# A change to a kernel

A Trainium2 kernel in raw Bass. Each change is traced through the code before it is run; then its result is given, and at the end why.

## The inputs

From the reference program:

~~~python
D_MODEL = 2048
BATCH = 1
SEQ = 512
DEPTH = 1
DEC_BATCH = 8
DEC_SEQ = 4
PAST_LEN = 2048
PAGE_SIZE = 128
D_MIX = D_MODEL
N_GROUPS = 4
D_GROUP = D_MIX // N_GROUPS
HEAD_DIM = 64
N_HEADS_FOX = D_GROUP // HEAD_DIM
N_HEADS_SB = D_GROUP // HEAD_DIM
POOL_WINDOWS = (2, 4, 8, 16)
POOL_MAX = max(POOL_WINDOWS)
POOL_CH = D_GROUP // len(POOL_WINDOWS)
CONV_W = 4
LRU_BLOCKS = 8
LRU_BLOCK_DIM = D_GROUP // LRU_BLOCKS
LRU_C = 8.0
D_FF = 4 * D_MODEL
D_IN = 9 * D_GROUP + N_HEADS_FOX
QBLOCK = 128
FORGET_BIAS = 2.0
EPS = 1e-6
kernel_name = 'hybrid_pool_rglru_fox_stickbreak_step'
~~~

The reference program's inputs, by name, type and shape:

~~~text
x_prompt: float32 [1, 512, 2048]
x_sample: float32 [8, 4, 2048]
cache_fox_kv: float32 [1, 160, 128, 2, 8, 64]
cache_fox_logf: float32 [1, 160, 128, 8]
cache_sb_kv: float32 [1, 160, 128, 2, 8, 64]
state_pool: float32 [1, 8, 15, 512]
state_conv: float32 [1, 8, 3, 512]
state_lru: float32 [1, 8, 512]
page_table: int32 [8, 16]
norm1_g: float32 [1, 2048]
w_in: float32 [1, 2048, 4616]
pool_w: float32 [1, 4, 128, 128]
pool_scale: float32 [1, 512]
conv_w: float32 [1, 4, 512]
conv_b: float32 [1, 512]
lru_wa: float32 [1, 8, 64, 64]
lru_ba: float32 [1, 512]
lru_wx: float32 [1, 8, 64, 64]
lru_bx: float32 [1, 512]
lru_lambda: float32 [1, 512]
fox_bf: float32 [1, 8]
fox_q_g: float32 [1, 64]
fox_k_g: float32 [1, 64]
out_g: float32 [1, 2048]
w_out: float32 [1, 2048, 2048]
norm2_g: float32 [1, 2048]
w_up: float32 [1, 2048, 8192]
w_down: float32 [1, 8192, 2048]
~~~

## The kernel

This version passes the check below. Parts that the changes do not touch are left out, as marked.

~~~python
from contextlib import ExitStack
import numpy as np
import concourse.bass as bass
from concourse import mybir
F32 = mybir.dt.float32
F32R = mybir.dt.float32r
I32 = mybir.dt.int32
ALU = mybir.AluOpType
ACT = mybir.ActivationFunctionType
AX_X = mybir.AxisListType.X
P = 128
D_MODEL, D_GROUP, D_FF = 2048, 512, 8192
SEQ, DEC_BATCH, DEC_SEQ = 512, 8, 4
NEW = DEC_BATCH * DEC_SEQ
TOK = SEQ + NEW
HALF = TOK // 2
# ... lines 17 to 19 left out
PAGE, PAST = 128, 2048
PAGES = PAST // PAGE
POOL_PAGES = 160
HEADS, HEAD_DIM = 8, 64
# ... lines 24 to 37 left out
UP_UNITS, DOWN_UNITS, ROW_PAIRS = 32, 48, 8
UNITS_MLP = UP_UNITS + DOWN_UNITS
HID_SLOTS, RING, RAW = 7, 4, 6
def window(s):
    return 2 * s // 3, 2 * (s + ROW_PAIRS) // 3
HID_LOADS = window(DOWN_UNITS - 1)[1]
FIRST_TILES = window(0)[1]
def user_of(i):
    return max(s for s in range(DOWN_UNITS) if window(s)[0] <= i)
A11, A12, A21, A22 = range(4)
P1, P2, P6, P5, P7, P4, P3 = range(7)
RUN = []
for _v in range(UNITS_MLP):
    RUN += [(_v, P1), (_v - 1, P3)] if _v not in (0, UP_UNITS) else [(_v - 1, P3)] * (_v > 0) + [(_v, P1)]
    RUN += [(_v, _o) for _o in (P2, P6, P5, P7, P4)]
RUN.append((UNITS_MLP - 1, P3))
X_HIGH_AT, X_LOW_AT = {0: P7, 1: P4, 2: P3}, {1: P7, 2: P4, 3: P3}
AT = {_x: _n for _n, _x in enumerate(RUN)}
def depth(v):
    if v < UP_UNITS:
        return D_MODEL // 256
    k0, k1 = window(v - UP_UNITS)
    return k1 - k0
# ... lines 61 to 67 left out
_W = [("norm1", 16), ("norm2", 16), ("out_g", 16), ("pool_scale", 4), ("conv_w", 16), ("conv_b", 4),
      ("ba", 4), ("bx", 4), ("lam", 4), ("fox_q", 1), ("fox_k", 1), ("fox_b", 1), ("head_row", 1)]
PARAM, _at = {}, 0
for _name, _n in _W:
    PARAM[_name] = _at
    _at += _n
N_PARAM = _at
_K = [("ident", P), ("ones", P), ("same_head", P), ("diagonal", P + 1),
      ("two_rows", HEADS), ("pool_rec", GT * POOL_MAX), ("before", P), ("sum_rows", HEADS), ("minus_one", 1)]
CONST, _at = {}, 0
for _name, _n in _K:
    CONST[_name] = _at
    _at += _n
N_CONST = _at
_D = [("fox_new", DEC_BATCH * NEW), ("sb_new", DEC_BATCH * NEW), ("own_head", D_GROUP), ("spread", P),
      ("after", P), ("same_row", P), ("query", DEC_SEQ)]
DCONST, _at = {}, 0
for _name, _n in _D:
    DCONST[_name] = _at
    _at += _n
N_DCONST = _at
# ... lines 89 to 95 stand in the diff
    A_RAW = A_CONST + 8192 + 4096 + 2176
    A_PROJ = A_RAW + 6 * CHUNK * 4
    SLOT = GT * TOK * 4
    A_ACT = A_PROJ + IN_GROUPS * SLOT
    A_END = 229344
    def at(name, shape, dt, offset):
        return nc.alloc_sbuf_tensor_at(name, shape, dt, offset=offset)
    class Region:
        def __init__(self, start, end):
            self.next, self.end = start, end
        def take(self, name, shape, dt=F32):
            size = int(np.prod(shape[1:])) * 4
            t = at(name, shape, dt, self.next)
            self.next += (size + 31) // 32 * 32
            assert self.next <= self.end, (name, self.next, self.end)
            return t
    r = Region(A_CONST, A_CONST + 8192)
    const = r.take("const", [P, N_CONST])
    par = r.take("par", [P, N_PARAM])
    logit = r.take("logit", [HEADS, TOK])
    derived = r.take("derived", [P, 24])
# ... lines 117 to 205 left out
    r = Region(A_PROJ + 8 * SLOT, A_ACT)
    n2_tmp = [r.take(f"n2_tmp{i}", [P, TOK]) for i in range(4)]
    r = Region(A_CONST + 8192, A_RAW)
    sum_tmp = [r.take(f"sum_tmp{i}", [P, TOK]) for i in range(2)]
    HALF_K = KT // 2
    A_N2 = A_PROJ + 8 * SLOT
    A_RES = A_PROJ + 4 * SLOT
    A_LINES = A_N2 + 8192
    A_XOP0 = A_LINES + 3 * HALF * 4
    XOP = 2 * HALF_K * HALF * 4
    A_UP_RAW = A_XOP0 + 2 * XOP
    A_UP_SUM = A_UP_RAW + RAW * 4096
    A_RING = BASE + XOP
    A_XOP6 = A_RING + 3 * 8192
    A_XOP = [A_XOP0, A_XOP0 + XOP, A_PROJ, A_PROJ + XOP, BASE, A_RES, A_XOP6]
    A_HID = A_RES + XOP
    assert A_UP_SUM + 2 * 4096 <= A_END
    x_op = [at(f"x_op{o}", [P, 2, HALF_K, HALF], F32R, A_XOP[o]) for o in range(7)]
    x_dif = {o: at(f"x_dif{o}", [P, HALF_K, HALF], F32, A_XOP[o] + XOP // 2) for o in (P6, P5, P7, P4)}
    up_raw = [at(f"up_raw{i}", [P, 1024], F32, A_UP_RAW + 4096 * i) for i in range(RAW)]
    up_sum = [at(f"up_sum{i}", [P, 1024], F32, A_UP_SUM + 4096 * i) for i in range(2)]
# ... lines 227 to 238 stand in the diff
    down_raw = [at(f"down_raw{i}", [P, 768], F32, DOWN_AT[x]) for i, x in enumerate((5, 0, 3, 4, 6, 7, 1, 2))]
    down_sum = [at(f"down_sum{i}", [P, 768], F32, A_UP_RAW + 3072 * (RAW + i)) for i in range(2)]
    down_ring = [at(f"down_ring{i}", [P, 2, 768], F32R, (A_RING + 6144 * i) if i < RING - 1 else A_N2) for i in range(RING)]
    A_ROWS = A_UP_RAW + 3072 * (RAW + 2)
    A_PAIR = [A_XOP0 + 2 * HID, A_PROJ + 2 * HID, A_ROWS, A_ROWS + 16 * HALF]
    A_PAIR += [A_RES + HID + 16 * HALF * j for j in range(4)]
    assert A_PAIR[3] + 16 * HALF <= A_END and A_PAIR[7] + 16 * HALF <= A_HID + 14 * HALF * 4
    rows = [at(f"rows{j}", [P, 4, HALF], F32, A_PAIR[j]) for j in range(ROW_PAIRS)]
    bank = ctx.enter_context(nc.psum_tensor("bank", [P, 8, 512], F32))
    spare = bank[:, 6:8, 0:HALF]
    def halves(x):
        return x.rearrange("p (h t) -> p h t", h=2)
    def high_of(row):
        return halves(row[:, 0:2 * SPAN])[:, :, 0:HALF]
    def low_a(row):
        return halves(row[:, 0:2 * SPAN])[:, :, HALF:SPAN]
    def low_b(row):
        return halves(row[:, 2 * SPAN:])
    gate_rows = proj[:, U_POOL, GT - 1]
    def turn_bank(n):
        return 4 + (n + 2) % 4
# ... lines 260 to 372 left out
    d_max = sem("d_max")
# ... lines 374 to 381 left out
    d_total = sem("d_total")
# ... lines 383 to 388 left out
    d_y = sem("d_y")
    x_joined = sem("x_joined")
    res_stored = [sem(f"res_stored{i}") for i in range(2)]
    hid_stored = sem("hid_stored")
    rows_loaded = [sem(f"rows_loaded{i}") for i in range(2)]
    first_in = [sem(f"first_in{o}") for o in range(7)]
    class After:
        def __init__(self, s, left):
            self.s, self.left = s, left
        def at(self, n):
            return self.s, self.left + n
    xr_in = [After(s, n) for s, n in zip(wo_loaded + v_first, (16 * KT // 2, 16 * KT // 2, 64, 64))]
    part_in = [After(s, n) for s, n in ((small_in, 5 * 16), (table_in, 16), (signs_in, 16), (early_outs, 4 * 16))]
    raw_in = [After(s, n) for s, n in zip(x_loaded + k_loaded[:2] + w_piece_in[:2], 4 * [16] + 2 * [1024] + 2 * [16])]
    hid_loaded = [After(s, n) for s, n in zip(v_loaded + k_loaded[2:] + [lf_gather], (1024, 1024, 960, 960, 1024, 1024, 144))]
    x_normed, x_mixed, product_done = After(d_shift, 16), After(d_weight, 16), After(d_pt, 16)
    x_op_high, x_op_low = After(f_score, 32), After(s_score, 32)
    s1_made, s2_made, s3_made, s4_made = (After(s, 32) for s in (f_max, f_exp, f_prob, s_prob))
    op_high, op_low = After(f_pt, 32), After(s_pt, 32)
    line_copied, combined = After(f_av, 32), After(s_av, 32)
# ... lines 409 to 415 stand in the diff
        def __init__(self, eng, s):
            self.eng, self.s, self.n = eng, s, 0
        def then(self, ins):
            ins.then_inc(self.s, 1)
            self.n += 1
            return self.n
        def wait(self, n=None):
            self.eng.wait_ge(self.s, self.n if n is None else n)
    ENGINES = 5
    def end_stage(eng, n):
        eng.sem_inc(stage_end, 1)
        eng.wait_ge(stage_end, ENGINES * n)
    def load_chunk(sp, c0, i=0, step=0):
        if not (c0 < 2 and step == 0):
            sp.wait_ge(w_low, c0 - 1 + step * i)
        sp.dma_start(w_raw[c0 % 2][:], weights[bass.ds(c0 - 1 + step * i, 1)].rearrange("a p n -> (a p) n")
                     ).then_inc(w_loaded[c0 % 2], 16)
    def high_part(act, c0, i=0, step=0):
        act.wait_ge(w_loaded[c0 % 2], 16 * (c0 // 2 + 1) + 8 * step * i)
        if c0 == 2 and step == 0:
# ... lines 436 to 438 left out
        nc.scalar.activation(w_hi[c0 % 2][:], w_raw[c0 % 2][:], ACT.Copy).then_inc(w_high, 1)
# ... lines 440 to 447 left out
    def low_part(dve, c0, i=0, step=0):
        dve.wait_ge(w_high, c0 + 1 + step * i)
        nc.vector.tensor_tensor(w_lo[c0 % 2][:], w_raw[c0 % 2][:], w_hi[c0 % 2][:].bitcast(F32),
                                ALU.subtract).then_inc(w_low, 1)
    def products(base, hi, lo, row, begin, end):
        spans = [(0, 0, SPAN), (1, SPAN, SPAN), (2, 2 * SPAN, 2 * THIRD)]
        def high():
            for b, t, n in spans:
                ins = nc.tensor.matmul(bank[:, base + b, 0:n], hi, row[:, t:t + n], start=begin, stop=end)
            return ins
        def low():
            for b, t, _ in spans[:2]:
                ins = nc.tensor.matmul(bank[:, base + b, 0:HALF], lo, row[:, t:t + HALF], start=False, stop=False)
            return ins
        if begin:
            high()
            return low()
        low()
# ... lines 466 to 519 left out
    def copy_extra(act, out, n, done, rows=P):
        act.wait_ge(strips, done)
        b = tile_of(n)
        nc.scalar.activation(out[:, :, 0:EXTRA], bank[0:rows, b:b + 2, HALF:SPAN], ACT.Copy)
        nc.scalar.activation(out[:, :, EXTRA:], halves(bank[0:rows, b + 2, 0:2 * THIRD]), ACT.Copy).then_inc(extra, 1)
# ... lines 525 to 528 left out
    def low_parts(row, src, s):
        x, hi = halves(src), high_of(row).bitcast(F32)
        nc.vector.tensor_tensor(low_a(row), x[:, :, 0:EXTRA], hi[:, :, 0:EXTRA], ALU.subtract)
        nc.vector.tensor_tensor(low_b(row), x[:, :, EXTRA:], hi[:, :, EXTRA:], ALU.subtract).then_inc(s, 1)
    def gained_low(row, src, gain, s):
        x, hi = halves(src), high_of(row).bitcast(F32)
        nc.vector.scalar_tensor_tensor(out=low_a(row), in0=x[:, :, 0:EXTRA], scalar=gain, in1=hi[:, :, 0:EXTRA],
                                       op0=ALU.mult, op1=ALU.subtract)
        nc.vector.scalar_tensor_tensor(out=low_b(row), in0=x[:, :, EXTRA:], scalar=gain, in1=hi[:, :, EXTRA:],
                                       op0=ALU.mult, op1=ALU.subtract).then_inc(s, 1)
    def square_tile(act, src, t, tmp, k0, t0):
        if t >= t0 + 2:
            act.wait_ge(summed, k0 + t - 1)
        elif t0 > 0:
            act.wait_ge(y_low, k0 + t - 1)
        nc.scalar.activation(tmp[t % 2][:], src, ACT.Square).then_inc(squares, 1)
# ... lines 545 to 554 left out
    def group_norm_act(act, own):
        act.wait_ge(d_comb, 2 * DEC_BATCH)
        root(act, own, group_root(0)[:], J_Y, GT)
        for t in range(2 * GT):
# ... lines 559 to 562 left out
            nc.scalar.activation(high_of(y_row(t)), halves(n2_tmp[t % 2][:]), ACT.Copy).then_inc(y_high, 1)
    def sum_square(dve, t, tmp, total, k0, t0):
        dve.wait_ge(squares, k0 + t + 1)
        if t == t0:
            nc.vector.tensor_copy(total[:], tmp[t % 2][:]).then_inc(summed, 1)
        else:
            dve.wait_ge(summed, k0 + t)
            nc.vector.tensor_tensor(total[:], total[:], tmp[t % 2][:], ALU.add).then_inc(summed, 1)
    def group_norm_dve(dve, early_copy):
        def low(t):
            dve.wait_ge(y_high, t + 1)
            low_parts(y_row(t), n2_tmp[t % 2][:], y_low)
        for t in range(2 * GT):
# ... lines 576 to 580 left out
            if t >= 1:
                low(t - 1)
            if t == 2:
                early_copy(LATE[1])
        low(2 * GT - 1)
# ... lines 586 to 623 left out
        before = len(range(i, 4 * UP_UNITS, RAW)) if i < RAW else 0
        return i, 16 * (before + (v - UP_UNITS) // 2 + 1)
    def raw(v, block_):
        i, _ = piece_slot(v, block_)
        return (up_raw if v < UP_UNITS else down_raw)[i][:, 0:P * depth(v)]
    def sums(v, i):
        return (up_sum if v < UP_UNITS else down_sum)[i][:, 0:P * depth(v)]
    def factor(v, o):
        return {P1: raw(v, A11), P2: raw(v, A12), P6: sums(v, 1), P5: sums(v, 0), P7: raw(v, A21), P4: raw(v, A22),
                P3: sums(v, 1)}[o]
    def part_of(n, i):
        u = RUN[n][0]
        return (ring if u < UP_UNITS else down_ring)[n % RING][:, i, 0:P * depth(u)]
    def freed(m):
        v, b = divmod(m, 4)
        return {A11: s3_made.at(v + 1) if v else op_low.at(1), A12: s4_made.at(v + 1), A21: op_low.at(AT.get((v, P7), 0) + 1),
                A22: op_low.at(AT.get((v, P4), 0) + 1)}[b]
    block = ctx.enter_context(nc.Block())
    @block.sync
    def _(sp):
# ... lines 644 to 669 left out
        for c in range(2, C_OUT):
# ... lines 671 to 691 left out
            if c == 24:
                sp.wait_ge(new_lf, 1)
                sp.wait_ge(lf_rows, 1)
                for b in range(DEC_BATCH):
                    r0 = ROWS * (b % 4) + ROWS - HEADS
                    k0 = 4 * PAGE + DEC_SEQ * b
                    sp.dma_start(decay[r0:r0 + HEADS, b // 4, k0:k0 + DEC_SEQ],
# ... lines 699 to 779 left out
        before = {0: (LAST_UP + 1, LAST_UP + 2), 1: (LAST_UP + 4,), 2: (LAST_UP,), 3: (LAST_UP + 1,),
                  6: (LAST_UP + 4, LAST_UP + 5), 7: (LAST_UP + 5, LAST_UP)}
        for v in range(UNITS_MLP):
            for b in (A11, A12, A21, A22) if v < UP_UNITS else (A21, A22, A11, A12) if v < UP_UNITS + 2 else (A11, A21, A12, A22):
# ... lines 784 to 787 left out
                elif v >= UP_UNITS and i in before:
                    for x in before[i]:
                        sp.wait_ge(*freed(x))
                elif v >= UP_UNITS:
                    sp.wait_ge(*product_done.at(AT[UP_UNITS - 1, P4] + 1))
                elif m >= RAW:
                    sp.wait_ge(*freed(m - RAW))
                if v < UP_UNITS:
                    src = w_up[v, b]
                else:
                    k0, k1 = window(v - UP_UNITS)
                    src = w_down[(v - UP_UNITS) % ROW_PAIRS, b][:, P * k0:P * k1]
# ... lines 800 to 807 left out
    def _(pool):
# ... lines 809 to 825 left out
        for g in range(GT):
# ... lines 827 to 856 left out
            nc.gpsimd.tensor_tensor(d[:], d[:], u, ALU.subtract).then_inc(pool_diff, 1)
# ... lines 858 to 866 left out
        def load_values(u):
# ... lines 868 to 877 left out
            for c in range(4) if u else (0, 1):
# ... lines 879 to 881 left out
                elif c == 0:
                    pool.wait_ge(strips, 4 * (C_OUT - 1) + 1)
                for j in range(4):
                    pool.dma_start(v_ring[:, n % V_SLOTS, j],
                                   (fox_v, sb_v)[x][bass.ds(pages[4 * j + c], 1)].rearrange("a p n -> (a p) n")
                                   ).then_inc(v_loaded[c], 16)
        pool.wait_ge(table_in, 16)
        load_values(0)
        pool.wait_ge(strips, 4 * C_OUT)
        nc.gpsimd.memset(c_prompt[:].bitcast(F32), 0.0).then_inc(q_cleared, 1)
        for x in range(2):
            own.then(nc.gpsimd.memset(q_pad[x][:], 0.0))
        own.wait()
        pool.sem_inc(q_cleared, 1)
        pool.wait_ge(v_turned, 5)
        nc.gpsimd.memset(pt_new[:], 0.0).then_inc(q_cleared, 1)
        for u in range(1, 2 * DEC_BATCH):
            load_values(u)
        end_stage(pool, 1)
        for j in range(ROW_PAIRS):
# ... lines 902 to 915 stand in the diff
            else:
                pool.wait_ge(*product_done.at(AT[UP_UNITS + user_of(i - HID_SLOTS), P3] + 1))
            q = i % UP_UNITS
            pool.wait_ge(hid_stored, 16 * (q + 1))
# ... lines 920 to 927 stand in the diff
            if j >= 2:
                pool.wait_ge(rows_loaded[j % 2], 16 * (j // 2))
# ... lines 930 to 950 stand in the diff
    def _(act):
        own = Own(act, act_own)
        def f(out, in_, func, **kw):
            return nc.scalar.activation(out, in_, func, **kw)
        act.wait_ge(par_in, 16)
        act.sem_inc(w_high, 1)
        for q in range(4):
            act.wait_ge(piece_loaded(q), 16)
            f(w_hi[1][:, piece(q)], w_raw[1][:, piece(q)], ACT.Copy).then_inc(piece_high(q)[0], 1)
            act.wait_ge(x_loaded[q], 16)
            for t in range(4 * q, 4 * q + 4):
                f(high_of(x_act[:, t]), halves(x_in[:, t]), ACT.Copy, scale=pcol("norm1", t)).then_inc(a_high, 1)
        def gate_copy():
            act.wait_ge(gate_mm, 1)
            f(halves(gate_rows), spare, ACT.Copy).then_inc(gate_parts, 1)
        def input_squares(q0):
            for q in range(q0, q0 + 2):
                f(x_sq[:, 4 * q:4 * q + 4], x_in[:, 4 * q:4 * q + 4], ACT.Square).then_inc(x_squares, 1)
        def softplus_lam():
            e1 = derived[:, 16:20]
# ... lines 971 to 1000 left out
        def input_scale(g):
# ... lines 1002 to 1004 left out
            f(lr[:], proj[:, G_LRU, g], ACT.Square).then_inc(gelu_in, 1)
# ... lines 1006 to 1008 left out
        def pool_out(g):
            act.wait_ge(src_out, 32)
            act.wait_ge(spare_mm, SPARE["pool", g] + 1)
            f(halves(proj[:, Y_POOL, g]), spare, ACT.Copy, scale=pcol("pool_scale", g)).then_inc(spare_read, 1)
        def head_square(t):
# ... lines 1014 to 1018 left out
            f(sq_tmp[:], proj[:, (FK, FQ)[t // 4], t % 4], ACT.Square).then_inc(head_sq, 1)
# ... lines 1020 to 1031 left out
        for c in range(1, C_OUT):
# ... lines 1033 to 1037 left out
            elif 3 <= c < C_OUT - 1:
# ... lines 1039 to 1045 left out
            if c == 5:
                act.wait_ge(consts_in, 16)
                f(ident_r[:], ident, ACT.Copy)
                f(diagonal_r[:], cc("diagonal", 0, P + 1), ACT.Copy)
                f(two_rows_r[:], cc("two_rows", 0, HEADS), ACT.Copy)
# ... lines 1051 to 1080 left out
        def v_store(n):
            act.wait_ge(v_turned, n + 1)
            x, tt = divmod(n, 5)
            if tt < 4:
                f(v_tok[x][:, tt], bank[:, turn_bank(n)], ACT.Copy).then_inc(v_stored, 1)
            else:
                act.wait_ge(c_ready, x + 1)
                f(v_new[x][0:NEW], bank[0:NEW, turn_bank(n)], ACT.Copy).then_inc(v_stored, 1)
# ... lines 1089 to 1092 left out
        f(c_prompt[0:HEADS], pc[0:HEADS], ACT.Copy).then_inc(v_stored, 1)
# ... lines 1094 to 1111 left out
        def prompt_turned(k):
# ... lines 1113 to 1116 left out
            f(pts[:, 0:n], bank[:, 2, 0:n], ACT.Copy).then_inc(s_ptsb, 1)
# ... lines 1118 to 1123 left out
        def prompt_out(k):
# ... lines 1125 to 1127 left out
            f(proj[o:o + HEAD_DIM, Y_SB, h // 2, P * q:P * q + P], bank[o:o + HEAD_DIM, 3, P:2 * P], ACT.Copy
              ).then_inc(s_y, 1)
        def seq_exp(u):
            act.wait_ge(d_max, u // 2 + 1)
# ... lines 1132 to 1147 left out
        def seq_turned(u):
# ... lines 1149 to 1153 left out
            own.then(f(pt_t[:], bank[:, 5].rearrange("p (j r) -> p j r", j=4), ACT.Copy))
            f(pt_new[0:NEW], bank[0:NEW, 6, 2 * P:3 * P], ACT.Copy).then_inc(d_ptsb, 1)
# ... lines 1156 to 1161 left out
        def early_square(n):
# ... lines 1163 to 1170 left out
            to = y_tmp[:] if r else y_total[:, g]
            f(to[:, 0:TOK - DEC_SEQ], proj[:, y_slot[g], r, 0:TOK - DEC_SEQ], ACT.Square).then_inc(y_part_sq, 1)
        def new_square(g):
            act.wait_ge(d_y, 2 * DEC_BATCH - 1 + g)
            f(y_new[:, g].rearrange("p t r -> p r t"), proj[:, y_slot[g], 0:GT - 1, TOK - DEC_SEQ:], ACT.Square
              ).then_inc(y_part_sq, 1)
        def last_square(g):
            act.wait_ge((f_y, s_y)[g], UNITS)
            f(n2_tmp[g][:], proj[:, y_slot[g], GT - 1], ACT.Square).then_inc(y_part_sq, 1)
# ... lines 1180 to 1221 left out
        def op_high_part(n):
# ... lines 1223 to 1225 left out
            if o in (P1, P2, P4):
                i, count = piece_slot(v, {P1: A11, P2: A12, P4: A22}[o])
                act.wait_ge(*raw_in[i].at(count))
            else:
                act.wait_ge(*{P6: s2_made, P5: s1_made, P7: s3_made, P3: s4_made}[o].at(v + 1))
            f(part_of(n, 0), factor(v, o), ACT.Copy).then_inc(op_high.s, 1)
# ... lines 1232 to 1246 left out
        def op_source(o):
            if o in x_dif:
                return x_dif[o][:]
            k0, h = {P1: (0, 0), P2: (HALF_K, 0), P3: (HALF_K, 1)}[o]
            return x_res[:, k0:k0 + HALF_K, HALF * h:HALF * h + HALF]
        X_READY = {P1: x_normed.at(8), P2: x_normed.at(KT), P6: x_mixed.at(2), P5: x_mixed.at(1), P7: x_mixed.at(3),
                   P4: x_mixed.at(4), P3: x_normed.at(KT)}
        def x_high(o):
            act.wait_ge(*X_READY[o])
            f(x_op[o][:, 0], op_source(o), ACT.Copy).then_inc(x_op_high.s, 1)
        x_high(P1)
        x_high(P2)
        op_high_part(RING - 1)
        x_high(P6)
        x_high(P5)
        def copy_line(v, n, line):
            act.wait_ge(*product_done.at(n + 1))
            if v:
                act.wait_ge(*combined.at(2 * v - (1 if line == ROOT_LINE else 0)))
            f(lines[:, line], bank[:, 4 * (v % 2) + X_BANK, 0:HALF], ACT.Copy).then_inc(line_copied.s, 1)
        def first_relu(v):
            act.wait_ge(*combined.at(2 * v + 1))
# ... lines 1269 to 1286 stand in the diff
            if o == P6:
                copy_line(v, n, MID_LINE)
            if o == P7:
                copy_line(v, n, TOP_LINE)
            if n + RING < len(RUN):
                op_high_part(n + RING)
            if n in X_HIGH_AT:
                x_high(X_HIGH_AT[n])
            if o == P4 and v < UP_UNITS:
                first_relu(v)
# ... lines 1297 to 1304 stand in the diff
        v = nc.vector
        dve.sem_inc(evac, 3)
        dve.sem_inc(extra, 1)
        dve.wait_ge(par_in, 16)
        dve.wait_ge(w_loaded[0], 16)
        v.tensor_tensor(w_gate[:], w_raw[0][:, 0:KT * ROWS].rearrange("p (k n) -> p k n", k=KT),
                        par[:, PARAM["norm1"]:PARAM["norm1"] + KT].rearrange("p (k n) -> p k n", n=1)
                        .to_broadcast([P, KT, ROWS]), ALU.mult).then_inc(w_low, 1)
        for q in range(4):
            dve.wait_ge(*piece_high(q))
            v.tensor_tensor(w_lo[1][:, piece(q)], w_raw[1][:, piece(q)], w_hi[1][:, piece(q)].bitcast(F32), ALU.subtract
                            ).then_inc(piece_low(q)[0], 1)
            for t in range(4 * q, 4 * q + 4):
                dve.wait_ge(a_high, t + 1)
                gained_low(x_act[:, t], x_in[:, t], pcol("norm1", t), a_low)
        def input_sums(first, end):
            for q in range(first, end):
                dve.wait_ge(x_squares, q + 1)
                if q >= 2:
                    dve.wait_ge(x_folds, q - 1)
# ... lines 1325 to 1344 left out
        def forget_sum():
            low = sq_tmp[0:HEADS]
            dve.wait_ge(scaled, 1)
            own.then(v.tensor_scalar(low, logit[:], par[0:HEADS, PARAM["fox_b"]:PARAM["fox_b"] + 1], 0.0,
# ... lines 1349 to 1351 left out
            v.tensor_tensor(logit[:], low, rs_tmp[0:HEADS], ALU.subtract).then_inc(new_lf, 1)
# ... lines 1353 to 1400 left out
        def recurrence(g):
# ... lines 1402 to 1421 left out
            def row(t):
                return t[:].rearrange("p b t -> p (b t)")
            own.then(v.tensor_tensor_scan(row(seq_h), row(seq_a), row(seq_u), 0.0, ALU.mult, ALU.add))
# ... lines 1425 to 1468 left out
        for c in range(1, C_OUT):
# ... lines 1470 to 1473 left out
            elif c == 2:
# ... lines 1475 to 1478 left out
            elif c + 1 < C_OUT:
# ... lines 1480 to 1531 left out
        v.tensor_tensor_scan(pc[0:HEADS], ones[0:HEADS, 0:1].to_broadcast([HEADS, SEQ]), logit[:, 0:SEQ], 0.0,
                             ALU.mult, ALU.subtract).then_inc(c_ready, 1)
# ... lines 1534 to 1536 left out
        v.tensor_tensor(c_prompt[HEAD_DIM:], pc[0:HEADS], c_prompt[0:HEADS].bitcast(F32), ALU.subtract).then_inc(c_ready, 1)
# ... lines 1538 to 1554 left out
        def prompt_sums(i):
# ... lines 1556 to 1563 left out
            v.tensor_tensor(a, z, pc[:, 0:n], ALU.subtract).then_inc(s_diff, 1)
# ... lines 1565 to 1571 left out
        def seq_max(u):
# ... lines 1573 to 1578 left out
            v.tensor_scalar(dstat[:, 3:4], dstat[:, 2:3], -1.0, None, ALU.mult).then_inc(d_max, 1)
# ... lines 1580 to 1582 left out
        def seq_sums(u):
# ... lines 1584 to 1592 left out
            own.then(v.tensor_tensor(d_p[:, 0:SEQ], bank[:, 4], d_r[:, 0:SEQ], ALU.subtract))
            v.tensor_tensor(d_p[:, SEQ:], bank[:, 5, 0:NEW], d_r[:, SEQ:], ALU.subtract).then_inc(d_diff, 1)
# ... lines 1595 to 1604 left out
        def seq_scale(u):
            if u % 2 == 0:
                dve.wait_ge(d_total, u // 2 + 1)
# ... lines 1608 to 1709 left out
        def op_low_part(n):
            u, o = RUN[n]
            dve.wait_ge(*op_high.at(n + 1))
            v.tensor_tensor(part_of(n, 1), factor(u, o), part_of(n, 0).bitcast(F32), ALU.subtract).then_inc(op_low.s, 1)
# ... lines 1714 to 1716 left out
        def sum_1(u):
            if u:
                dve.wait_ge(*op_low.at(AT[u - 1, P5] + 1))
# ... lines 1720 to 1722 left out
        def sum_2(u):
            if u:
                dve.wait_ge(*op_low.at(AT[u - 1, P3] + 1))
            raw_here(u, A11)
            dve.wait_ge(*s1_made.at(u + 1))
            v.tensor_tensor(sums(u, 1), sums(u, 0), raw(u, A11), ALU.subtract).then_inc(s2_made.s, 1)
        def sum_3(u):
            dve.wait_ge(*s1_made.at(u + 1))
            raw_here(u, A11)
            v.tensor_tensor(raw(u, A21), raw(u, A11), raw(u, A21), ALU.subtract).then_inc(s3_made.s, 1)
        def sum_4(u):
            dve.wait_ge(*op_low.at(AT[u, P6] + 1))
            raw_here(u, A12)
            dve.wait_ge(*s2_made.at(u + 1))
            v.tensor_tensor(sums(u, 1), raw(u, A12), sums(u, 1), ALU.subtract).then_inc(s4_made.s, 1)
# ... lines 1738 to 1766 left out
        def mixed(o, a, b):
            v.tensor_tensor(x_dif[o][:], a, b, ALU.subtract).then_inc(x_mixed.s, 1)
        def x_low(o, src):
            dve.wait_ge(*x_op_high.at(o + 1))
            v.tensor_tensor(x_op[o][:, 1], src, x_op[o][:, 0].bitcast(F32), ALU.subtract).then_inc(x_op_low.s, 1)
        for t in range(HALF_K + 3):
            normed_row(t)
        x_low(P1, quarter(0, 0))
# ... lines 1775 to 1777 left out
        mixed(P5, quarter(0, 1), quarter(0, 0))
        x_low(P2, quarter(1, 0))
        op_low_part(RING - 1)
        dve.wait_ge(*x_mixed.at(1))
        mixed(P6, quarter(1, 1), x_dif[P5][:])
        mixed(P7, quarter(1, 1), quarter(0, 1))
        dve.wait_ge(*x_mixed.at(3))
        dve.wait_ge(*x_op_low.at(1))
        mixed(P4, quarter(1, 0), x_dif[P6][:])
        x_low(P6, x_dif[P6][:])
        x_low(P5, x_dif[P5][:])
        def first_ends(u):
            dve.wait_ge(*line_copied.at(3 * u + 3))
            if 1 <= u <= UP_UNITS:
                dve.wait_ge(*a_squared.at(u))
            elif u > UP_UNITS:
                dve.wait_ge(*a_joined.at(u - UP_UNITS))
            v.tensor_tensor(ends_a[:], lines[:, ROOT_LINE:TOP_LINE + 1:2], banks(u, 0), ALU.add
                            ).then_inc(combined.s, 1)
        def second_ends(u):
            dve.wait_ge(*product_done.at(AT[u, P3] + 1))
            if 1 <= u <= UP_UNITS:
                dve.wait_ge(*b_squared.at(2 * u))
                dve.wait_ge(*hid_first.at(2 * u))
            elif u > UP_UNITS:
# ... lines 1803 to 1819 stand in the diff
            if s < ROW_PAIRS:
                dve.wait_ge(rows_loaded[j % 2], 16 * (j // 2 + 1))
            else:
                dve.wait_ge(*a_joined.at(s - ROW_PAIRS + 1))
            dve.wait_ge(*combined.at(2 * u + 1))
            v.tensor_tensor(rows[j][:, 0:4:3], rows[j][:, 0:4:3], ends_a[:], ALU.add).then_inc(a_joined.s, 1)
        def join_b(u):
            s = u - UP_UNITS
            j = s % ROW_PAIRS
            if s >= ROW_PAIRS:
                dve.wait_ge(*b_joined.at(s - ROW_PAIRS + 1))
            dve.wait_ge(*combined.at(2 * u + 2))
            v.tensor_tensor(rows[j][:, 1:3], rows[j][:, 1:3], ends_b[:], ALU.add).then_inc(b_joined.s, 1)
        for n, (u, o) in enumerate(RUN):
            if o == P7:
                first_ends(u)
            if o == P3:
                second_ends(u)
            if n in X_LOW_AT:
                x_low(X_LOW_AT[n], x_dif[X_LOW_AT[n]][:] if X_LOW_AT[n] in x_dif else quarter(1, 1))
            if n + RING < len(RUN):
                op_low_part(n + RING)
            if o == P1:
                sum_4(u)
            if o == P2 and 1 <= u <= UP_UNITS:
# ... lines 1845 to 1852 stand in the diff
                {P6: sum_1, P5: sum_2, P7: sum_3}[o](u + 1)
        join_b(UNITS_MLP - 1)
    @block.tensor
    def _(pe):
        mm = nc.tensor.matmul
        pe.sem_inc(strips, 4)
        def gate_products(q):
            pe.wait_ge(x_loaded[q], 16)
            for t in range(4):
                for h in range(2):
                    ins = mm(spare[ROWS * t:ROWS * t + ROWS, h], w_gate[:, 4 * q + t],
                             x_in[:, 4 * q + t, h * HALF:h * HALF + HALF], start=(q == 0), stop=(q == 3))
            if q == 3:
                ins.then_inc(gate_mm, 1)
        def first_products(q):
            hi = w_hi[1][:].rearrange("p (k n) -> p k n", k=KT)
            lo = w_lo[1][:].rearrange("p (k n) -> p k n", k=KT)
            pe.wait_ge(*piece_low(q))
            for t in range(4 * q, 4 * q + 4):
                pe.wait_ge(a_low, t + 1)
# ... lines 1873 to 1985 left out
        def turn(k, x):
# ... lines 1987 to 1989 left out
            elif k >= 1:
# ... lines 1991 to 2051 left out
        def seq_stat(u):
            pe.wait_ge(d_max, u // 2 + 1)
            pe.wait_ge(d_prob, u + 1)
            nc.tensor.transpose(bank[0:1, 4, 0:P], dstat[:, 3:4], ident).then_inc(d_stat, 1)
        def seq_sum(u):
            pe.wait_ge(d_part, u // 2 + 1)
            mm(bank[:, 4, 202:203], dc("same_row", 0, P), dstat[:, 7:8], start=True, stop=True).then_inc(d_total, 1)
# ... lines 2059 to 2079 left out
        def early_product(i, part_):
            t, h = divmod(i, 2)
            if part_ == 0:
# ... lines 2083 to 2086 left out
                elif i >= 1:
# ... lines 2088 to 2156 left out
        mean_square()
        BANK = {P1: X_BANK, P2: 0, P6: X_BANK, P5: 1, P7: X_BANK, P4: 2, P3: 1}
        def product(n):
            u, o = RUN[n]
            pe.wait_ge(*op_high.at(n + 1))
            if o == P1 and u >= 2:
                pe.wait_ge(*line_copied.at(3 * (u - 1)))
            if o in (P2, P5, P4) and u >= 2:
                pe.wait_ge(*combined.at(2 * (u - 1)))
            if o == P6:
                pe.wait_ge(*line_copied.at(3 * u + 1))
            if o == P7:
                pe.wait_ge(*line_copied.at(3 * u + 2))
            if o == P3:
                pe.wait_ge(*combined.at(2 * u + 1))
            if u == 0:
                pe.wait_ge(*x_op_high.at(o + 1))
            k0 = window(u - UP_UNITS)[0] if u >= UP_UNITS else 0
            out = bank[:, 4 * (u % 2) + BANK[o], 0:HALF]
            first, last = o in (P1, P2, P5, P4), depth(u) - 1
            def operand(k):
# ... lines 2178 to 2190 stand in the diff
                pe.wait_ge(*x_op_low.at(o + 1))
            for k in range(depth(u)):
                mm(out, part_of(n, 0)[:, P * k:P * k + P], operand(k)[:, 1], start=False, stop=False, skip_group_check=True)
            pe.wait_ge(*op_low.at(n + 1))
            for k in range(depth(u)):
                ins = mm(out, part_of(n, 1)[:, P * k:P * k + P], operand(k)[:, 0], start=False, stop=(k == last),
                         skip_group_check=True)
            ins.then_inc(product_done.s, 1)
        for n in range(len(RUN)):
            product(n)
    ctx.close()
def constants():
    c = np.zeros((P, N_CONST), np.float32)
    def put(name, a):
        c[:, CONST[name]:CONST[name] + a.shape[1]] = a
    i, j = np.indices((P, P))
    put("ident", (i == j).astype(np.float32))
    put("ones", np.ones((P, P), np.float32))
    put("same_head", (i // HEAD_DIM == j // HEAD_DIM).astype(np.float32))
    row, key = np.indices((P, P + 1))
    put("diagonal", np.where(key <= row, 0, MASKED).astype(np.float32))
# ... lines 2212 to 2214 left out
    row, h = np.indices((P, HEADS))
    put("two_rows", (row % HEAD_DIM == h).astype(np.float32))
# ... lines 2217 to 2220 left out
    row, b, k = np.indices((P, DEC_BATCH, NEW))
    query = row % DEC_SEQ
    mine = (k // DEC_SEQ == b) & (row // ROWS == 3)
    put_d("fox_new", np.where(mine & (k % DEC_SEQ <= query), 0, MASKED).astype(np.float32).reshape(P, -1))
    put_d("sb_new", np.where(mine & (k % DEC_SEQ < query), 0, MASKED).astype(np.float32).reshape(P, -1))
    row, c_ = np.indices((P, D_GROUP))
    put_d("own_head", (row % ROWS // DEC_SEQ == c_ // HEAD_DIM).astype(np.float32))
# ... lines 2228 to 2233 left out
    row, t = np.indices((P, DEC_SEQ))
    put_d("query", (row % DEC_SEQ == t).astype(np.float32))
    return c, d
def kernel(**inputs):
# ... lines 2238 to 2251 left out
    w_up = a["w_up"][0].reshape(2, 8, P, 32, 2, P).transpose(3, 4, 0, 2, 1, 5).reshape(32, 4, P, -1)
    down = a["w_down"][0].reshape(32, 2, P, 8, 2, P).transpose(3, 4, 1, 2, 0, 5)
    w_down = down[:, :, :, :, np.arange(HID_LOADS) % 32].reshape(8, 4, P, -1)
# ... lines 2255 to 2282 left out
    arrays = {
        "xT": feature_major(x, 1), "w_forget": w_forget, "weights": weights, "w_early": tiles(w_out[:2 * D_GROUP])[list(EARLY_TILES)], "params": params, "consts": consts,
        "dconsts": dconsts,
        "pool_w": a["pool_w"][0].transpose(1, 0, 2),
        "lru_w": np.stack([block_diagonal(a["lru_wa"][0]), block_diagonal(a["lru_wx"][0])], axis=1),
        "state_pool": feature_major(a["state_pool"][0], 2), "state_conv": feature_major(a["state_conv"][0], 2),
        "state_lru": feature_major(a["state_lru"][0], 1),
        "fox_k": fox_k, "fox_v": fox_v, "sb_k": sb_k, "sb_v": sb_v,
        "logf_cache": a["cache_fox_logf"][0].transpose(0, 2, 1).reshape(-1, PAGE),
        "page_rows": np.repeat(table.reshape(2, 4, 4, 4).transpose(1, 2, 0, 3).reshape(16, 8), HEADS, axis=0),
        "page_ids": table.reshape(1, -1), "w_up": w_up, "w_down": w_down,
    }
    arrays = {k: np.ascontiguousarray(v) for k, v in arrays.items()}
    shapes = {
        "y_out": (ROW_PAIRS, P, 4, HALF), "kv_out": (3, P, GT, TOK), "sv_prompt": (P, GT, D_GROUP), "sv_new": (NEW, D_GROUP),
        "logf_out": (HEADS, TOK),
        "pool_p": (P, GT, POOL_MAX - 1), "conv_p": (P, GT, CONV_W - 1), "lru_p": (P, GT),
        "pool_s": (P, GT, DEC_BATCH, POOL_MAX - 1), "conv_s": (P, GT, DEC_BATCH, CONV_W - 1),
        "lru_s": (P, GT, DEC_BATCH),
    }
    nc = bacc.Bacc("TRN2", target_bir_lowering=False, num_devices=1)
    args = {k: nc.dram_tensor(k, v.shape, mybir.dt.from_np(v.dtype), kind="ExternalInput").ap() for k, v in arrays.items()}
# ... lines 2305 to 2311 stand in the diff
        y = np.swapaxes(y, 0, 1)
        return np.moveaxis(y.reshape((-1,) + y.shape[2:]), 0, -1)
    y = got["y_out"].reshape(8, P, 2, 2, HALF).transpose(3, 4, 0, 2, 1).reshape(TOK, D_MODEL)
    kv = [tokens_major(got["kv_out"][i]).reshape(TOK, HEADS, HEAD_DIM) for i in range(3)]
    sv = np.concatenate([got["sv_prompt"].transpose(1, 0, 2).reshape(SEQ, D_GROUP), got["sv_new"]])
    kv.append(sv.reshape(TOK, HEADS, HEAD_DIM))
    fox, sb = np.stack(kv[:2], axis=1), np.stack(kv[2:], axis=1)
    logf = got["logf_out"].T
    def new(v):
        return v[SEQ:].reshape((1, DEC_BATCH, DEC_SEQ) + v.shape[1:])
    return (y[:SEQ].reshape(1, SEQ, D_MODEL), y[SEQ:].reshape(DEC_BATCH, DEC_SEQ, D_MODEL),
            fox[None, None, :SEQ], logf[None, None, :SEQ], sb[None, None, :SEQ],
            tokens_major(got["pool_p"])[None, None], tokens_major(got["conv_p"])[None, None],
            tokens_major(got["lru_p"])[None, None],
            new(fox), new(logf), new(sb),
            tokens_major(got["pool_s"])[None], tokens_major(got["conv_s"])[None], tokens_major(got["lru_s"])[None])
~~~

## The check

Each version is built for the chip and then run in the instruction-level simulator with its race detector on. The run must end, and the outputs must be finite and agree with the reference within bounds. A version can fail by a data race, a semaphore race, a deadlock, NaN or inf, wrong values, a read of memory that it has not written, or a refusal by the build. The simulator fills memory that was never written with NaN and refuses most reads of bytes that still belong to an earlier tile.

## Change 1, to the kernel above

~~~diff
--- before.py
+++ after.py
@@ -89,7 +89,7 @@
 def build_step(nc, xT, w_forget, weights, w_early, params, consts, dconsts, pool_w, lru_w, state_pool,
                state_conv, state_lru, fox_k, fox_v, sb_k, sb_v, logf_cache, page_rows, page_ids,
                y_out, kv_out, sv_prompt, sv_new, logf_out, pool_p, conv_p, lru_p, pool_s, conv_s, lru_s, part,
-               w_up, w_down, res, hid_parts):
+               w_up, w_down, res, hid_early, hid_parts):
     ctx = ExitStack()
     BASE = 16512
     A_CONST = BASE
@@ -227,12 +227,11 @@
     A_SLOT = [A_RING, A_RING + 8192, A_RING + 2 * 8192, A_N2]
     ring = [at(f"ring{i}", [P, 2, 1024], F32R, A_SLOT[i]) for i in range(RING)]
     lines = at("lines", [P, 3, HALF], F32, A_LINES)
-    hid_out = at("hid_out", [P, 7, 2, HALF], F32R, A_HID)
-    hid_h, hid_f = hid_out[:, :, 0], hid_out[:, :, 1].bitcast(F32)
+    hid_f = [at(f"hid_f{i}", [P, 7, HALF], F32, A_HID + 7 * HALF * 4 * i) for i in range(2)]
     ends_b = at("ends_b", [P, 2, HALF], F32, A_HID + 14 * HALF * 4)
     ends_a = at("ends_a", [P, 2, HALF], F32, A_XOP6 + XOP)
     HID = 14 * HALF * 4
-    hid_in = [at(f"hid_in{o}", [P, n, HID_SLOTS, 2, HALF], F32R, a)
+    hid_in = [at(f"hid_in{o}", [P, n, 2, HID_SLOTS, HALF], F32R, a)
               for o, n, a in ((P1, 2, A_XOP0), (P6, 2, A_PROJ), (P7, 1, BASE), (P4, 1, A_RES), (P3, 1, A_XOP6))]
     IN_AT = {P1: (0, 0), P2: (0, 1), P6: (1, 0), P5: (1, 1), P7: (2, 0), P4: (3, 0), P3: (4, 0)}
     DOWN_AT = [A_UP_RAW + 3072 * i for i in range(RAW)] + [A_RING + 3072 * i for i in (6, 7)]
@@ -409,7 +408,7 @@
     a_relu, a_squared = After(s_ln, 32), After(s_diff, 32)
     b_relu, b_squared = After(d_ln, 8), After(d_diff, 8)
     hid_first, hid_second, hid_mixed = (After(s, 8) for s in (d_stat, d_top, d_part))
-    hid_high, hid_ready = After(d_total, 8), After(d_max, 8)
+    hid_hi, hid_lo = After(d_total, 8), After(d_max, 8)
     a_joined, b_joined = After(d_own, 16), After(d_prob, 16)
     n_outs = [0]
     class Own:
@@ -902,14 +901,23 @@
             pool.wait_ge(added, 2 * j + 2)
             pool.dma_start(res[j], x_res[:, 2 * j:2 * j + 2].rearrange("p i n -> p (i n)")).then_inc(res_stored[j // 7], 16)
         def store_hidden(u):
-            pool.wait_ge(*hid_ready.at(u + 1))
-            pool.dma_start(hid_parts[u], hid_out[:].bitcast(F32)).then_inc(hid_stored, 16)
+            pool.wait_ge(*hid_mixed.at(u + 1))
+            if u:
+                pool.wait_ge(hid_stored, 16 * u)
+            to = hid_early[:, :, u].rearrange("o p n -> p o n") if u < FIRST_TILES else hid_parts[u - FIRST_TILES]
+            pool.dma_start(to, hid_f[u % 2][:]).then_inc(hid_stored, 16)
         LAST = UP_UNITS - 1
         def load_first(o):
             r, a = IN_AT[o]
+            pool.wait_ge(hid_stored, 16 * FIRST_TILES)
             pool.wait_ge(*product_done.at(AT[LAST, o] + 1))
-            pool.dma_start(hid_in[r][:, a, 0:FIRST_TILES].bitcast(F32),
-                           hid_parts[0:FIRST_TILES, :, o].rearrange("q p i n -> p q i n")).then_inc(first_in[o], 16)
+            pool.dma_start(hid_in[r][:, a, 1, 0:FIRST_TILES].bitcast(F32), hid_early[o]).then_inc(first_in[o], 16)
+        def low_first(o):
+            r, a = IN_AT[o]
+            pool.wait_ge(*hid_hi.at(o + 1))
+            low = hid_in[r][:, a, 1, 0:FIRST_TILES]
+            nc.gpsimd.tensor_tensor(low, low.bitcast(F32), hid_in[r][:, a, 0, 0:FIRST_TILES].bitcast(F32), ALU.subtract
+                                    ).then_inc(hid_lo.s, 1)
         def load_hidden(i):
             if i < HID_SLOTS:
                 pool.wait_ge(*product_done.at(AT[LAST, P3] + 1))
@@ -920,8 +928,17 @@
             for o in (P1, P6, P7, P4, P3):
                 r, _ = IN_AT[o]
                 n = 2 if o in (P1, P6) else 1
-                pool.dma_start(hid_in[r][:, :, i % HID_SLOTS].bitcast(F32), hid_parts[q, :, o:o + n]
-                               ).then_inc(hid_loaded[i % HID_SLOTS].s, 16)
+                if q < FIRST_TILES:
+                    row = hid_early[o:o + n, :, q].rearrange("o p n -> p o n")
+                else:
+                    row = hid_parts[q - FIRST_TILES, :, o:o + n]
+                pool.dma_start(hid_in[r][:, :, 1, i % HID_SLOTS].bitcast(F32), row).then_inc(hid_loaded[i % HID_SLOTS].s, 16)
+        def low_hidden(i):
+            pool.wait_ge(*hid_hi.at(7 + 5 * (i - FIRST_TILES + 1)))
+            for r in range(5):
+                low = hid_in[r][:, :, 1, i % HID_SLOTS]
+                nc.gpsimd.tensor_tensor(low, low.bitcast(F32), hid_in[r][:, :, 0, i % HID_SLOTS].bitcast(F32), ALU.subtract
+                                        ).then_inc(hid_lo.s, 1)
         def load_rows(j):
             pool.wait_ge(res_stored[0], 16 * 7)
             pool.wait_ge(res_stored[1], 16)
@@ -930,21 +947,26 @@
             pool.dma_start(rows[j][:].rearrange("p b n -> p (b n)"), res[j]).then_inc(rows_loaded[j % 2], 16)
         for u in range(LAST - 1):
             store_hidden(u)
-        for o in (P1, P2, P6, P5):
+        for o in range(7):
             load_first(o)
-        store_hidden(LAST - 1)
-        for o in (P7, P4, P3):
-            load_first(o)
+            if o >= 2:
+                low_first(o - 2)
         load_rows(0)
         load_hidden(FIRST_TILES)
+        low_first(P4)
+        low_first(P3)
+        store_hidden(LAST - 1)
+        low_hidden(FIRST_TILES)
+        store_hidden(LAST)
         load_rows(1)
-        store_hidden(LAST)
         load_hidden(FIRST_TILES + 1)
+        low_hidden(FIRST_TILES + 1)
         load_rows(2)
         load_rows(3)
         pool.wait_ge(hid_stored, 16 * UP_UNITS)
         for i in range(HID_SLOTS, HID_LOADS):
             load_hidden(i)
+            low_hidden(i)
             if i - HID_SLOTS < 4:
                 load_rows(i - HID_SLOTS + 4)
     @block.scalar
@@ -1269,18 +1291,28 @@
             f(ends_a[:], ends_a[:], ACT.Relu).then_inc(a_relu.s, 1)
         def first_squares(v):
             act.wait_ge(*a_relu.at(v + 1))
-            if v:
-                act.wait_ge(hid_stored, 16 * v)
-            f(hid_f[:, 0:7:6], ends_a[:], ACT.Square).then_inc(a_squared.s, 1)
+            if v >= 2:
+                act.wait_ge(hid_stored, 16 * (v - 1))
+            f(hid_f[v % 2][:, 0:7:6], ends_a[:], ACT.Square).then_inc(a_squared.s, 1)
         def second_squares(v):
             act.wait_ge(*combined.at(2 * v + 2))
             f(ends_b[:], ends_b[:], ACT.Relu).then_inc(b_relu.s, 1)
             act.wait_ge(*b_relu.at(v + 1))
-            f(hid_f[:, P2], ends_b[:, 1], ACT.Square).then_inc(b_squared.s, 1)
+            f(hid_f[v % 2][:, P2], ends_b[:, 1], ACT.Square).then_inc(b_squared.s, 1)
             f(ends_b[:, 0], ends_b[:, 0], ACT.Square).then_inc(b_squared.s, 1)
-        def hidden_high(v):
-            act.wait_ge(*hid_mixed.at(v + 1))
-            f(hid_h, hid_f, ACT.Copy).then_inc(hid_high.s, 1)
+        def high_first(o):
+            r, a = IN_AT[o]
+            act.wait_ge(first_in[o], 16)
+            f(hid_in[r][:, a, 0, 0:FIRST_TILES], hid_in[r][:, a, 1, 0:FIRST_TILES].bitcast(F32), ACT.Copy).then_inc(hid_hi.s, 1)
+        def high_hidden(i):
+            act.wait_ge(*hid_loaded[i % HID_SLOTS].at(80 * ((i + HID_SLOTS - FIRST_TILES) // HID_SLOTS)))
+            for r in range(5):
+                f(hid_in[r][:, :, 0, i % HID_SLOTS], hid_in[r][:, :, 1, i % HID_SLOTS].bitcast(F32), ACT.Copy
+                  ).then_inc(hid_hi.s, 1)
+        HIGH_FIRST = {AT[UP_UNITS - 1, o] + 3: o for o in range(7)}
+        HIGH_HIDDEN = {AT[UP_UNITS, P4] + 1: FIRST_TILES, AT[UP_UNITS + 1, P5]: FIRST_TILES + 1}
+        for i in range(HID_SLOTS, HID_LOADS):
+            HIGH_HIDDEN[AT[UP_UNITS + user_of(i - HID_SLOTS), P3] + 3] = i
         for n, (v, o) in enumerate(RUN):
             if o == P1:
                 copy_line(v, n, ROOT_LINE)
@@ -1297,8 +1329,10 @@
             if o == P3 and v < UP_UNITS:
                 first_squares(v)
                 second_squares(v)
-            if o == P6 and 1 <= v <= UP_UNITS:
-                hidden_high(v - 1)
+            if n in HIGH_FIRST:
+                high_first(HIGH_FIRST[n])
+            if n in HIGH_HIDDEN:
+                high_hidden(HIGH_HIDDEN[n])
     @block.vector
     def _(dve):
         own = Own(dve, dve_own)
@@ -1803,17 +1837,15 @@
                 dve.wait_ge(*b_joined.at(u - UP_UNITS))
             v.tensor_tensor(ends_b[:], lines[:, MID_LINE:TOP_LINE + 1], banks(u, 1), ALU.add).then_inc(combined.s, 1)
         def mix_hidden(u):
+            hf = hid_f[u % 2]
             dve.wait_ge(*a_squared.at(u + 1))
             dve.wait_ge(*b_squared.at(2 * u + 2))
-            v.tensor_tensor(hid_f[:, P5], ends_b[:, 0], hid_f[:, P1], ALU.subtract).then_inc(hid_first.s, 1)
-            v.tensor_tensor(hid_f[:, P7], hid_f[:, P3], ends_b[:, 0], ALU.subtract).then_inc(hid_first.s, 1)
+            v.tensor_tensor(hf[:, P5], ends_b[:, 0], hf[:, P1], ALU.subtract).then_inc(hid_first.s, 1)
+            v.tensor_tensor(hf[:, P7], hf[:, P3], ends_b[:, 0], ALU.subtract).then_inc(hid_first.s, 1)
             dve.wait_ge(*hid_first.at(2 * u + 1))
-            v.tensor_tensor(hid_f[:, P6], hid_f[:, P3], hid_f[:, P5], ALU.subtract).then_inc(hid_second.s, 1)
+            v.tensor_tensor(hf[:, P6], hf[:, P3], hf[:, P5], ALU.subtract).then_inc(hid_second.s, 1)
             dve.wait_ge(*hid_second.at(u + 1))
-            v.tensor_tensor(hid_f[:, P4], hid_f[:, P2], hid_f[:, P6], ALU.subtract).then_inc(hid_mixed.s, 1)
-        def hidden_low(u):
-            dve.wait_ge(*hid_high.at(u + 1))
-            v.tensor_tensor(hid_f, hid_f, hid_h.bitcast(F32), ALU.subtract).then_inc(hid_ready.s, 1)
+            v.tensor_tensor(hf[:, P4], hf[:, P2], hf[:, P6], ALU.subtract).then_inc(hid_mixed.s, 1)
         def join_a(u):
             s = u - UP_UNITS
             j = s % ROW_PAIRS
@@ -1845,8 +1877,6 @@
                 mix_hidden(u - 1)
             if o == P2 and u > UP_UNITS:
                 join_b(u - 1)
-            if o == P5 and 1 <= u <= UP_UNITS:
-                hidden_low(u - 1)
             if o == P4 and u >= UP_UNITS:
                 join_a(u)
             if u + 1 < UNITS_MLP and o in (P6, P5, P7):
@@ -2178,13 +2208,12 @@
                 if u < UP_UNITS:
                     return x_op[o][:, :, k]
                 r, a = IN_AT[o]
-                return hid_in[r][:, a, (k0 + k) % HID_SLOTS]
+                return hid_in[r][:, a, :, (k0 + k) % HID_SLOTS]
+            if u == UP_UNITS:
+                pe.wait_ge(*hid_lo.at(o + 1))
+            elif u > UP_UNITS and o == P1:
+                pe.wait_ge(*hid_lo.at(7 + 5 * (k0 + depth(u) - FIRST_TILES)))
             for k in range(depth(u)):
-                i = k0 + k
-                if u == UP_UNITS and k == 0:
-                    pe.wait_ge(first_in[o], 16)
-                if u > UP_UNITS and o == P1 and i >= FIRST_TILES:
-                    pe.wait_ge(*hid_loaded[i % HID_SLOTS].at(80 * ((i + HID_SLOTS - FIRST_TILES) // HID_SLOTS)))
                 cols = slice(P * k, P * k + P)
                 mm(out, part_of(n, 0)[:, cols], operand(k)[:, 0], start=(first and k == 0), stop=False, skip_group_check=True)
             if u == 0:
@@ -2305,7 +2334,8 @@
     args |= {k: nc.dram_tensor(k, s, F32, kind="ExternalOutput").ap() for k, s in shapes.items()}
     args["part"] = nc.dram_tensor("part", (P, KT, TOK), F32, kind="Internal").ap()
     args["res"] = nc.dram_tensor("res", (ROW_PAIRS, P, 4 * HALF), F32, kind="Internal").ap()
-    args["hid_parts"] = nc.dram_tensor("hid_parts", (UP_UNITS, P, 7, 2, HALF), F32, kind="Internal").ap()
+    args["hid_early"] = nc.dram_tensor("hid_early", (7, P, FIRST_TILES, HALF), F32, kind="Internal").ap()
+    args["hid_parts"] = nc.dram_tensor("hid_parts", (UP_UNITS - FIRST_TILES, P, 7, HALF), F32, kind="Internal").ap()
     build_step(nc, **args)
     got = run_bass_kernel_spmd(nc, [arrays], core_ids=[0]).results[0]
     def tokens_major(y):
~~~

### Trace

1. Hunks in order.
 - The signature gains `hid_early`.
 - `hid_out` becomes two buffers `hid_f[0..1]` at A_HID, and `hid_in` becomes [P, n, 2, 7, HALF].
 - `hid_high`/`hid_ready` become `hid_hi`/`hid_lo` on the same bases.
 - Pool: stores leave from `hid_f[u % 2]`, one at a time. Loads bring one fp32 plane into part 1. `low_first` and `low_hidden` subtract on GpSimd, and the closing sequence is reordered.
 - ACT: `hidden_high` goes. `high_first`, `high_hidden` and the two dictionaries come.
 - DVE: `mix_hidden` uses `hf`, and `hidden_low` goes.
 - PE: the operand index moves, and waits on `first_in`/`hid_loaded` become waits on `hid_lo`.
 - DRAM: `hid_early` (7, P, 5, 272) and `hid_parts` (27, P, 7, 272).

2. Space and shapes. HALF is 272. Each `hid_f` takes 7*272*4 = 7616 bytes, and two take 15232, so they end exactly at `ends_b`, A_HID + 15232. `hid_in[P1]` is 2*2*7*272*4 = 30464 bytes, which is 2*HID, where `rows0` begins. `hid_early[:, :, u]` rearranged is [P, 7, 272] and matches `hid_f`. `hid_early[o]` is [P, 5, 272] and matches `[:, a, 1, 0:5]`. For u = 5, `hid_parts[0]` is [P, 7, 272], and u = 31 gives index 26 of 27. The shapes agree.

3. Can ACT overwrite `hid_f` while its store reads it? For v = 2 the wait is `hid_stored` 16, so store 0 has ended. For v = 31 it is 480, so stores 0 to 29 have ended, and store 29 used buffer 1. Stores are serialized by `pool.wait_ge(hid_stored, 16 * u)`, so each value names one set of DMAs, as the Trainium skill's DMA page requires when a semaphore is shared. The DVE writes in `mix_hidden` follow `a_squared`, which follows that ACT wait. No overlap.

4. Does a store see all seven planes? It waits on `hid_mixed`, raised by the P4 write. DVE waited for `a_squared` and `b_squared` before it. The P7 write is issued before the P6 and P4 writes on VectorE, whose queue the Trainium skill's PSUM page calls strict FIFO. The store is covered.

5. Positions in RUN. v = 0 fills 0 to 5. For v = 1 to 31, (v,P1) is at 7v-1, (v-1,P3) at 7v, and P2, P6, P5, P7, P4 at 7v+1 to 7v+5. So v = 31 has P1 216, P2 218, P6 219, P5 220, P7 221, P4 222. The v = 32 branch gives (31,P3) 223, (32,P1) 224, P2 225, P6 226, P5 227, P7 228, P4 229. Then (33,P1) is 230, (32,P3) is 231 and (33,P5) is 234.

6. First tiles. HIGH_FIRST is 219:P1, 221:P2, 222:P6, 223:P5, 224:P7, 225:P4, 226:P3, so `hid_hi` reaches 7 at ACT step 226. Does the pool's order feed them? `load_first(P1)` waits for 217 products and `load_first(P6)` for 220, after which `low_first(P1)` waits for `hid_hi` 1, given at ACT step 219. That step's `copy_line` needs product 219, which needs nothing from `hid_lo`. At ACT step 224 `copy_line` needs product 224, and PE there waits for `hid_lo` 1, already served. Products 225 to 229 need `hid_lo` 2 to 6. `low_first(P4)` follows `load_hidden(5)`, which needs 224 products and a finished store 5. This part advances.

7. Stores near the end. `store_hidden(30)` now sits after `low_first(P3)`. Does ACT step 223 need it? `first_squares(31)` waits for 16*30, which is stores 0 to 29, all issued earlier. `mix_hidden(31)` at DVE step 225 waits on ACT only. No cycle there.

8. Tile 5, the first single tile. The load is issued by the pool after 224 products. The conversion on ACT is placed by `AT[UP_UNITS, P4] + 1: FIRST_TILES`, which is 229 + 1 = 230. It adds 5 to `hid_hi`, making 12. `low_hidden(5)` waits for `hid_hi.at(7 + 5 * 1)` = 12 and then brings `hid_lo` from 7 to 12.

9. Who consumes tile 5 first? window(1) is 2//3 = 0 to 18//3 = 6, so u = 33 has k0 = 0 and depth 6. PE, in `product(230)`, o = P1, waits for `hid_lo.at(7 + 5 * (0 + 6 - 5))` = 12 before any matmul. Product 230 therefore needs `low_hidden(5)` complete.

10. Does ACT reach `high_hidden(5)` without product 230? Step 230 is (33, P1), and the loop body opens with `if o == P1: copy_line(v, n, ROOT_LINE)`. Its first line is `act.wait_ge(*product_done.at(n + 1))`, that is 231 products, which includes product 230. The call `high_hidden(HIGH_HIDDEN[n])` is the last line of the same body. ACT cannot pass `copy_line` to reach it.

11. The circle: ACT waits for product 230; PE waits in product 230 for `hid_lo` 12; the pool waits in `low_hidden(5)` for `hid_hi` 12; only ACT, behind its wait, can supply increments 8 to 12. Could another increment help? `hid_hi.s` is raised in the printed ACT code only by `high_first` (7) and `high_hidden`, and `hid_lo.s`, past its base of 8, only by `low_first` (7) and `low_hidden`. `product_done` rises once per product. The bases 8 and 16 are offsets for earlier uses and are reached by the unchanged decode code. Nothing breaks the circle, and no timing changes it.

12. Later tiles for contrast. Tile 6 is converted at step 234, an o = P5 step with no `copy_line`, and is first needed at u = 35. Tile 7 is converted at 238 + 3 = 241 and first needed at u = 36, product 251. Only tile 5 is placed one step too late.

13. Races before step 230. GpSimd reads SBUF only and has no PSUM operand. Its low subtraction runs in place after ACT's read, by `hid_hi`. The DMA into part 1 precedes ACT by `first_in`. `load_first` writes over `x_op` only after the matching product. `rows0` lies in the tail of `x_op[P2]`, whose product 218 the pool has already awaited. The hidden-tile inputs are all ordered, so none of these is met sooner.

14. Weighing: one fault is certain on every schedule, the ACT, PE and pool circle at RUN position 230. The forecast is that the run stops there with instructions waiting on each other.

Verdict before the run: it deadlocks (chance of passing: 3 in 100).

### Result

The version deadlocked.

~~~text
DeadlockException: Deadlock detected!
simulate(): machine quiescent with 46 timeline(s) still parked — deadlock:
  core 0 I-13143: parked on SemWait { wait: SyncWait { sync_type: semaphore, id: 192, ant_name: Some("f_pt"), wait_mode: sem_ge_imm, wait_value: Some(267), wait_reg: None }, receive_overhead_ns: 7 }
  core 0 I-2302: parked on SemWait { wait: SyncWait { sync_type: semaphore, id: 193, ant_name: Some("s_pt"), wait_mode: sem_ge_imm, wait_value: Some(268), wait_reg: None }, receive_overhead_ns: 0 }
  core 0 I-27308: parked on SemWait { wait: SyncWait { sync_type: semaphore, id: 226, ant_name: Some("d_max"), wait_mode: sem_ge_imm, wait_value: Some(20), wait_reg: None }, receive_overhead_ns: 29 }
~~~

## Trying a fix

Steps 8 to 11 found it. Of the three waits shown out of 46, `d_max` 20 is base 8 plus `hid_lo` 12, PE's wait in product 230; `f_pt` 267 is `op_high` 235, held behind ACT's `copy_line`. Tile 5 must be converted before step 230; step 12 clears later tiles.

~~~diff
--- before.py
+++ after.py
@@ -1311,5 +1311,5 @@
                   ).then_inc(hid_hi.s, 1)
         HIGH_FIRST = {AT[UP_UNITS - 1, o] + 3: o for o in range(7)}
-        HIGH_HIDDEN = {AT[UP_UNITS, P4] + 1: FIRST_TILES, AT[UP_UNITS + 1, P5]: FIRST_TILES + 1}
+        HIGH_HIDDEN = {AT[UP_UNITS, P4]: FIRST_TILES, AT[UP_UNITS + 1, P5]: FIRST_TILES + 1}
         for i in range(HID_SLOTS, HID_LOADS):
             HIGH_HIDDEN[AT[UP_UNITS + user_of(i - HID_SLOTS), P3] + 3] = i
~~~

At position 229, a P4 step, ACT has no `copy_line`, and `high_hidden(5)` waits only for a load that the pool issues after 224 products, store 5 and `hid_hi` 5. ACT gives that fifth count at position 224. `hid_hi` then reaches 12 before `copy_line` asks for product 230. Counts and addresses stay as they were. The remaining risk is a race or a build refusal in the GpSimd subtraction that the deadlock hid; the orders recounted for it look sound. Chance of passing: 88 in 100.

The patched version passed the check.

The run confirms that position 229 ends the deadlock in the simulator; the patched version was not run on a chip. It does not test the change's other hunks alone. The build refusal named in the try was no open risk: each version is built before it is run, change 1 had been built when its run deadlocked, and the patch only moves the same instructions. The patch cures the fault: the same conversion is issued one step sooner. It keeps the whole change. Testing `HIGH_HIDDEN` ahead of `copy_line` in ACT's loop body would serve too, by the same reading (not run).

## Why change 1 failed

The rule comes from the code: an engine's program runs in order, so a wait that can be met, directly or through other engines, only after an increment placed behind it in the same program blocks that engine for good. A chip's engines, synchronized only through semaphores, would hang too (not run). Before change 1, PE waited directly for the DMA (`first_in`, `hid_loaded`), and no ACT conversion stood between.

The trace in hindsight. Steps 9 to 11 decided it, and they hold.

The recounted positions (223 for (31,P3), 229 for (32,P4), 230 for (33,P1)), the tile 6 and 7 positions 234 and 241, and the byte sums all hold.

Step 4 is thin. It closes the P7 plane on "strict FIFO", while `hid_first.at(2 * u + 1)` does not cover that write. The store rests on `hid_mixed`, which a later write on the same engine raises. The kernel before change 1 rested on the same order, since its `hidden_high` read all of `hid_f` after `hid_mixed` alone. Both passed in the simulator, and neither was run on a chip. Step 11 leans on left-out decode lines for the base counts; the message's `d_max` 20 follows from the printed `After(d_max, 8)` and does not show how many increments arrived.

To carry over. When a change inserts a new engine stage between a load and its consumer, check that the stage's place in that engine's loop comes before any wait that depends, directly or through another engine, on the product that needs it, including waits at the top of the same loop body.
